# A change to a kernel

A Trainium2 kernel in Tile. Each change is traced through the code before it is run; then its result is given, and at the end why.

## The inputs

From the reference program:

~~~python
D_MODEL = 2048
BATCH = 1
SEQ = 256
DEPTH = 1
DEC_BATCH = 8
DEC_SEQ = 1
PAST_LEN = 2048
PAGE_SIZE = 128
HEAD_DIM = 64
ATT_WIDTH = D_MODEL // 2
N_Q_HEADS = ATT_WIDTH // HEAD_DIM
N_KV_HEADS = 4
GQA_GROUP = N_Q_HEADS // N_KV_HEADS
KV_WIDTH = N_KV_HEADS * HEAD_DIM
RWKV_WIDTH = D_MODEL - ATT_WIDTH
RWKV_HEADS = RWKV_WIDTH // HEAD_DIM
WINDOW = 128
BLOCK = 128
N_BUCKETS = 32
MAX_DISTANCE = 128
DECAY_LORA = 64
AAA_LORA = 64
GATE_LORA = 128
D_FF = 5504
ATT_COLS = ATT_WIDTH + 2 * KV_WIDTH
SHIFT_COLS = 3 * RWKV_WIDTH + DECAY_LORA + AAA_LORA + GATE_LORA
IN_COLS = ATT_COLS + SHIFT_COLS
RMS_EPS = 1e-5
GN_EPS = 64e-5
FFN_RES = 0.5
kernel_name = "hymba_swa_sink_rwkv7_macaron_step"
~~~

The reference program's inputs, by name, type and shape:

~~~text
x_prompt: float32 [1, 256, 2048]
x_sample: float32 [8, 1, 2048]
cache_k: float32 [1, 8, 128, 4, 64]
cache_v: float32 [1, 8, 128, 4, 64]
state_wkv: float32 [1, 8, 16, 64, 64]
state_shift: float32 [1, 8, 3328]
rel_bias: float32 [32, 16]
ffn1_norm: float32 [1, 2048]
ffn1_w_gate: float32 [1, 2048, 5504]
ffn1_w_up: float32 [1, 2048, 5504]
ffn1_w_down: float32 [1, 5504, 2048]
mix_norm: float32 [1, 2048]
w_in: float32 [1, 2048, 4864]
attn_sinks: float32 [1, 16]
shift_mu: float32 [1, 3328]
decay_w0: float32 [1, 1024]
decay_w2: float32 [1, 64, 1024]
aaa_a0: float32 [1, 1024]
aaa_a2: float32 [1, 64, 1024]
gate_g2: float32 [1, 128, 1024]
key_k: float32 [1, 1024]
key_a: float32 [1, 1024]
bonus_r_k: float32 [1, 16, 64]
ln_x_w: float32 [1, 1024]
ln_x_b: float32 [1, 1024]
w_out: float32 [1, 2048, 2048]
ffn2_norm: float32 [1, 2048]
ffn2_w_gate: float32 [1, 2048, 5504]
ffn2_w_up: float32 [1, 2048, 5504]
ffn2_w_down: float32 [1, 5504, 2048]
final_norm: float32 [2048]
~~~

## The kernel

This version passes the check below. Parts that the changes do not touch are left out, as marked.

~~~python
import math
from contextlib import ExitStack, nullcontext
import numpy as np
import concourse.bass as bass
import concourse.tile as tile
from concourse import mybir
F32 = mybir.dt.float32
F32R = mybir.dt.float32r
AF = mybir.ActivationFunctionType
ALU = mybir.AluOpType
AX = mybir.AxisListType
P = 128
NP = 256
NB = 8
T = NP + NB
D = 2048
KD = 16
FF = 5504
NF = 43
NPAIR = 8
NSH = 26
NIN = 38
HALF = (slice(0, 64), slice(64, 128))
PARTS = [8, 7, 7, 7, 7, 7]
BATCH = [2, 2, 2, 2]
CH, NRAW, NHL = 4, 6, 4
NACC, NM = 3, 5
NH, NQ, NT, NLD = 16, 8, 16, 8
ROW = 320
NWARM = 11
NGM, NKR, NUV, NTT, NBT = 10, 5, 3, 2, 5
LAG = (8, 8, 5, 8)
P1 = (1, 3, 1, 1)
P2 = (2, 4, 1, 1)
TURN = 4
HOP = 3
NSTEP = 3
DWAIT = (11, 13, 13, 7)
PW = (2, 1, 3, 3, 9)
PZ = (2, 4, 2, 4)
PX = (1, 2, 1, 1)
DL = 2
XA = 3
ROWS = ((0, 96), (96, 96), (192, 72))
ALPHA = math.exp(-0.5)
LKV = 26
AHEAD = [*range(3, 20), *range(26, 30)]
SEQ = [('b', 0), ('b', 1), ('b', 2), ('kv', 0), ('kv', 1), ('kv', 2), ('kv', 3), ('q', 0), ('q', 1), ('q', 2), ('q', 3), ('b', 3), ('q', 4), ('q', 5), ('q', 6), ('q', 7)]
PASS = [[0, 1, 2, 3], [8, 9, 10, 11, 12, 13, 14, 15], [4, 5, 6, 7]]
VG1, VGM, VG2, VGF = 0, 16, 32, 48
VMU, VKK, VKA, VA0, VW0, VRK, VLW, VLB, VSK, VSD = 64, 90, 98, 106, 114, 122, 130, 138, 146, 162
NVEC = 163
CID, CBO, CCM, CMK = 0, 128, 256, 384
def body(tc, I, O):
    nc = tc.nc
    V, A, G, TE, SP = nc.vector, nc.scalar, nc.gpsimd, nc.tensor, nc.sync
    cnt = [0]
    big = [None]
    def uid(s):
        cnt[0] += 1
        return f"{s}{cnt[0]}"
    def tt(e, out, a, b, op):
        return e.tensor_tensor(out=out, in0=a, in1=b, op=op)
    def stt(out, a, s, b, op0, op1):
        return V.scalar_tensor_tensor(out=out, in0=a, scalar=s, in1=b, op0=op0, op1=op1)
    def ts(e, out, a, s1, op0, s2=None, op1=None):
        k = {} if op1 is None else dict(op1=op1)
        e.tensor_scalar(out=out, in0=a, scalar1=s1, scalar2=s2, op0=op0, **k)
    def act(out, in_, f, **k):
        return A.activation(out=out, in_=in_, func=f, **k)
    def bc(ap, shape):
        return ap.broadcast_to(list(shape))
    def mm(out, lhsT, rhs, start=True, stop=True, **k):
        return TE.matmul(out, lhsT, rhs, start=start, stop=stop, **k)
    def behind(i):
        tc.add_manual_dep(i.ins, big[0].ins.name, mybir.DependencyInfo(mybir.DependencyClass.NoSync, mybir.DependencyReason.SCHED_ONLY))
        return i
    tasks = []
    def tick(hold=()):
        for g in list(tasks):
            if g not in hold and next(g, tasks) is tasks:
                tasks.remove(g)
    def drain(only, hold=()):
        while any(g in only for g in tasks):
            tick(hold)
    def spawn(g):
        tasks.append(g)
        return g
    def pause(n):
        for _ in range(n):
            yield
    with ExitStack() as ctx:
        cp = ctx.enter_context(tc.tile_pool(name="cp", bufs=1))
        sp = ctx.enter_context(tc.tile_pool(name="sp", bufs=1))
        wp = ctx.enter_context(tc.tile_pool(name="wp", bufs=1))
        pp = ctx.enter_context(tc.tile_pool(name="pp", bufs=1, space=bass.MemoryType.PSUM))
        dp = ctx.enter_context(tc.tile_pool(name="dp", bufs=1, space=bass.MemoryType.DRAM))
        cur = [None]
        def blk(tag, n, dt=F32):
            t = sp.tile([P, n * ROW + (16 if tag == "e" else 0)], dt, tag=tag, bufs=1, name=uid(tag))
            return [t[:, j * ROW:j * ROW + T] for j in range(n)]
        def pairs(*rows):
            return [(t[j], t[j - 1]) for t in rows for j in range(len(t) - 1, 0, -2)]
        def tmp(shape=(P, T), dt=F32):
            pool, n = cur[0]
            return pool.tile(list(shape), dt, tag="t", bufs=n, name=uid("t"))
        def acc():
            return pp.tile([P, 512], F32, tag="acc", bufs=NACC, name=uid("acc"))
        def mp():
            return pp.tile([P, 512], F32, tag="m", bufs=NM, name=uid("m"))
        def chunk(src, n, e, ahead=True):
            w = n * P
            with tc.high_priority() if ahead else nullcontext():
                raw = wp.tile([P, CH * P], F32, tag="raw", bufs=NRAW, name=uid("raw"))
                hi = wp.tile([P, CH * P], F32R, tag="hi", bufs=NHL, name=uid("hi"))
                lo = wp.tile([P, CH * P], F32R, tag="lo", bufs=NHL, name=uid("lo"))
                SP.dma_start(raw[:, :w], src)
                A.copy(hi[:, :w], raw[:, :w])
                tt(e, lo[:, :w], raw[:, :w], hi[:, :w].bitcast(F32), ALU.subtract)
            return hi, lo
        def gemm(ps, src, xs, step=None, rng=None, ahead=True, ready=None, kept=None):
            n = len(xs)
            for k0 in range(0, n, CH):
                k1 = min(n, k0 + CH)
                if rng and k0 not in rng:
                    continue
                hi, lo = kept if kept and k1 == n else ready or chunk(src[:, k0 * P:k1 * P], k1 - k0, V, ahead)
                for k in range(k0, k1):
                    xh, xl = xs[k]
# ... lines 130 to 135 left out
        vec = cp.tile([P, NVEC], F32, name="vec")
        C = cp.tile([P, 512], F32, name="C")
        ss = cp.tile([P, NSH, NB], F32, name="ss")
        ones = cp.tile([P, P], F32, name="ones")
        G.memset(ones, 1.0)
        eps = cp.tile([P, 2], F32, name="eps")
# ... lines 142 to 147 left out
        def vc(i):
            return vec[:, i:i + 1]
        class Norm:
            def __init__(self, col, to=None, sq=None, most=2, gains=None):
                self.gains = vec[:, col:col + KD] if gains is None else gains
                self.most, self.xs, self.sums = most, [], [[], []]
                self.to, self.sq, self.free = to, sq, []
            def split(self, x, pin=False):
                k = len(self.xs)
                g = self.gains[:, k:k + 1]
                hi, lo = self.to[k]
                keep = tc.keep_in_program_order if pin else lambda i: i
                ins = keep(act(hi, x, AF.Copy, scale=g))
                keep(stt(lo, x, g, hi.bitcast(F32), ALU.mult, ALU.subtract))
                self.xs.append((hi, lo))
                return ins
            def square(self, x, e=0, pin=False):
                if not (self.sums[0] or self.sums[1] or self.free):
                    self.free = list(self.sq)
                sq = self.free.pop(0)
                keep = tc.keep_in_program_order if pin else lambda i: i
                if e:
                    keep(tt(V, sq, x, x, ALU.mult))
                else:
                    keep(act(sq, x, AF.Square))
                self.sums[e].append(sq)
# ... lines 174 to 178 left out
            def rstd(self, r):
                ps = mp()
                p = self.sums[0] + self.sums[1]
                for i, q in enumerate(p):
                    mm(ps[:, :T], ones, q, i == 0, i == len(p) - 1)
                act(r, ps[:, :T], AF.Sqrt, scale=1.0 / D, bias=eps[:, 0:1])
                V.reciprocal(r, r)
                return r
        def early(pi):
            keep = tc.keep_in_program_order
            if pi == 1:
                keep(A.dma_start(vec, I["vec"]))
                keep(A.dma_start(C, I["cst"]))
                keep(A.dma_start(ss, I["shs"]))
        copies = [(n, c, b) for n, c in (("ks", "ck"), ("vs", "cv")) for b in range(NB)]
        def copy_one():
            n, c, b = copies.pop()
            tc.keep_in_program_order(A.dma_start(O[n][b, 0:127, :], I[c][b, 1:128, :]))
        def hblock(nf):
            h = cur[0][0].tile([P, max(PARTS), 2, ROW], F32R, tag="h", bufs=2, name=uid("h"))
            return [(h[:, k, 1, :T], h[:, k, 0, :T]) for k in reversed(range(nf))]
        def ffn(nrm, xr, gu, dn, nxt, load, begin=None, side=None, ready=None, end=None):
            rstd = None
            f0 = 0
            for pi, nf in enumerate(PARTS):
# ... lines 204 to 208 left out
                if first:
# ... lines 210 to 213 left out
                    for k0 in range(0, KD, CH):
# ... lines 215 to 217 left out
                        for i, ps in enumerate(banks):
                            with tc.issue_after(at.ins) if begin and k0 == 0 < i else nullcontext():
                                gemm(ps, gu[i // 2, i % 2], xs, rng=(k0,), ahead=False, ready=ready)
                            ready = None
                            if i >= len(banks) - CH and k0 + CH < KD:
                                load(k0 + CH + i - len(banks) + CH)
                    for f in range(n0):
                        raw = [tmp(), tmp()]
                        V.tensor_copy(raw[0], banks[2 * f][:, :T])
                        A.copy(raw[1], banks[2 * f + 1][:, :T])
                        late.append((f, *raw))
                for f in range(f0 + n0 if first else f0, f0 + nf):
                    pgu = [acc(), acc()]
                    if first and f == n0:
                        sq = iter(range(KD))
                        def step():
                            for k in [x for _, x in zip(range(2), sq)]:
                                nrm.square(xr[k], k % 2, True)
                    else:
                        step = None
                    if begin and pi and copies:
# ... lines 239 to 247 left out
                    now = [late.pop()]
                    for _ in range(len(late) if last else min(len(late), 2 if first and f == n0 + 1 else 1)):
                        now.append(late.pop(0))
                    for j, pg, pu in now:
                        E = V if last else G
# ... lines 253 to 259 left out
                        hi, lo = hs[j - f0]
                        A.copy(hi, u)
                        tt(E, lo, u, hi.bitcast(F32), ALU.subtract)
                if pi == len(PARTS) - 1:
                    nrm.xs = None
# ... lines 265 to 274 left out
        def split_early(fp):
# ... lines 276 to 278 left out
            while todo or raw or parts:
                if parts:
                    to, both = parts.pop()
                    for d, x in zip(to, both):
                        keep(SP.dma_start(d, x.bitcast(F32) if len(d.shape) == 2 else x.bitcast(F32).rearrange("p (k c) -> p k c", k=2)))
                if raw:
                    to, x = raw.pop()
                    hi, lo = (fp.tile([P, CH * P], F32R, tag=n, bufs=2, name=uid(n)) for n in ("eh", "el"))
                    keep(A.copy(hi, x))
                    keep(tt(V, lo, x, hi.bitcast(F32), ALU.subtract))
                    parts.append((to, (hi, lo)))
                if todo:
                    src, to = todo.pop(0)
                    x = fp.tile([P, CH * P], F32, tag="er", bufs=2, name=uid("er"))
                    keep(SP.dma_start(x, src))
                    raw.append((to, x))
                yield
        def first_ffn(n2):
            def load(k0):
                return n1.split(xr[k0], True)
            def nxt(o):
                n2.split(xr[o])
                n2.square(xr[o])
                A.dma_start(xsp[o], xr[o])
            with tc.tile_pool(name="f1", bufs=1) as fp:
                cur[0] = (fp, NH)
                x0 = fp.tile([P, KD + T], F32, name="x0")
# ... lines 306 to 311 left out
                for e, j0, j1 in ((A, 1, 2), (SP, 2, 4)):
                    xg = fp.tile([P, j1 - j0, T], F32, name=uid("x"))
                    e.dma_start(xg, I["xT"][:, j0:j1, :])
                    xr += [xg[:, j] for j in range(j1 - j0)]
                def more(q):
                    xg = fp.tile([P, 4, T], F32, tag="x", bufs=3, name=uid("x"))
                    tc.keep_in_program_order(A.dma_start(xg, I["xT"][:, q * 4:q * 4 + 4, :]))
                    xr.extend(xg[:, j] for j in range(4))
# ... lines 320 to 322 left out
        def dec_state(fp, XR):
# ... lines 324 to 326 left out
            def bj(i):
                return bc(XR[:, i:i + 1, :], shp)
            for k in range(64 // n):
                r = slice(k * n, k * n + n)
                S, t1, t2 = (fp.tile(list(shp), F32, tag="sd", bufs=9, name=uid("sd")) for _ in range(3))
                SP.dma_start(S, I["st"][:, r, :])
                yield
                keep(tt(V, t1, bc(XR[:, 3, r].unsqueeze(2), shp), bj(4), ALU.mult))
                keep(tt(V, S, S, bj(1), ALU.mult))
                keep(tt(V, t2, bc(XR[:, 0, r].unsqueeze(2), shp), bj(2), ALU.mult))
                keep(tt(V, S, S, t2, ALU.subtract))
                keep(tt(V, S, S, t1, ALU.add))
                yield
                SP.dma_start(O["wkvs"][:, r, :], S)
        def mixing(n2, n3, XD, XR):
            with tc.tile_pool(name="mx", bufs=1) as mx:
                cur[0] = (mx, NT)
                return mixing_body(mx, n2, n3, XD, XR)
        def mixing_body(mx, n2, n3, XD, XR):
            def fix(shape, name):
                return mx.tile(list(shape), F32, name=name)
            def ring(shape, tag, bufs):
                return mx.tile(list(shape), F32, tag=tag, bufs=bufs, name=uid(tag))
            def load(src, shape):
                t = ring(shape, "ld", NLD)
                SP.dma_start(t, src)
                return t
            ident, bo, cm = C[:, CID:CID + P], C[:, CBO:CBO + P], C[:, CCM:CCM + P]
            msk = C[:, CMK:CMK + P]
            keep = fix((P, NP), "keep")
            G.memset(keep, 1.0)
            G.memset(keep.rearrange("p (c t) -> p c t", c=4)[:, :, 0:1], 0.0)
# ... lines 359 to 361 left out
            PJ = [fix((P, 268), f"pj{i}") for i in range(3)]
# ... lines 363 to 377 left out
            scr = [dp.tile([BATCH[b] * 16, 1024], F32, tag=f"sa{b}", name=f"sa{b}") for b in range(nbat)]
# ... lines 379 to 381 left out
            def fetch(i):
                if i >= len(AHEAD):
                    return
                if not early:
                    early[None] = sp.tile([P, 8 * ROW], F32, tag="o", bufs=1, name=uid("o"))
                x = early[None][:, 16 + i % 2 * 8 * P:16 + (i % 2 + 1) * 8 * P]
                with tc.high_priority():
                    SP.dma_start(x.rearrange("p (e c) -> p e c", e=2), kept[i])
                early[AHEAD[i]] = [x[:, e * CH * P:(e + 1) * CH * P].bitcast(F32R) for e in range(2)]
            def win(t):
                ps = acc()
                if t + 1 == AHEAD[0] or t in AHEAD:
                    fetch(AHEAD.index(t) + 1 if t in AHEAD else 0)
                gemm(ps, I["win"][t], n2.xs, tick, kept=early.get(t))
                if not have[0]:
                    n2.rstd(rs)
                    have[0] = True
                return ps
            def shifted(t, d):
                ps = win(t)
                pj = PJ[t % 3]
                with tc.high_priority():
                    tt(V, pj[:, 1:1 + T], ps[:, :T], rs, ALU.mult)
                G.tensor_copy(shc[:, t, :], pj[:, NP:NP + NB + 1])
                act(d[:, :NP], pj[:, 0:NP], AF.Copy, scale=vc(VMU + t))
                A.copy(d[:, NP:], ss[:, t, :])
                stt(d, pj[:, 1:1 + T], nmu[:, t:t + 1], d, ALU.mult, ALU.add)
                return d
            lor = blk("e", 2, F32R)
            gate = [mx.tile([P, T], F32R, name=f"gate{i}") for i in range(2)]
            def parts(src):
                return [load(src[:, e], (P, 256)).bitcast(F32R) for e in range(2)]
            class Batch:
                pass
            def c4(x):
                return x[:, :NP].rearrange("p (c t) -> p c t", c=4)
            def prep(p, bt, k, xrr, xk, xv):
                lw = parts(low[:, p])
# ... lines 420 to 434 left out
                W, Wi = tmp((P, 4, 65)), tmp((P, 4, 64))
                V.tensor_tensor_scan(Wi.rearrange("p c t -> p (c t)"), keep, sg[:, :NP], 0.0, ALU.mult, ALU.add)
                G.memset(W[:, :, 0:1], 1.0)
                act(W[:, :, 1:65], Wi, AF.Exp, scale=-ALPHA)
                act(Wi, Wi, AF.Exp, scale=ALPHA)
                tc.keep_in_program_order(act(XD[:, 1, p, :], sg[:, NP:T], AF.Exp, scale=-ALPHA))
                G.tensor_copy(wc[:, p, :], W[:, :, 64])
                yield from pause(PW[1])
# ... lines 443 to 450 left out
                BK, KR = ring((P, 4, 3, 64), "bk", 2), ring((P, 3, 4, 64), "kr", NKR)
# ... lines 452 to 456 left out
                tt(V, BK[:, :, 1, :], c4(kx), Wi, ALU.mult)
                ts(G, XD[:, 6, p, :], kk[:, NP:T], 0.5, ALU.mult)
                for i, src in ((2, b), (3, xv), (4, kx), (5, xrr)):
                    G.tensor_copy(XD[:, i, p, :], src[:, NP:T])
                dq = rk[:, T:].rearrange("p (s b) -> p s b", s=2)
                tt(G, XD[:, 7, p, :], XD[:, 1, p, :], XD[:, 5, p, :], ALU.mult)
                tt(G, dq, XD[:, 2:5:2, p, :], bc(XD[:, 5:6, p, :], (P, 2, NB)), ALU.mult)
                vp = mp()
                for tb in range(2):
                    TE.transpose(vp[:, tb * P:(tb + 1) * P], xv[:, tb * P:(tb + 1) * P], ident)
                for e in range(2):
                    for h in range(2):
                        A.copy(bt.UV[HALF[1 - h], e:4:2, k, HALF[h]],
                               vp[HALF[e], :256].rearrange("p (c t) -> p c t", c=2)[:, :, HALF[h]])
                yield from pause(PW[2])
# ... lines 472 to 475 left out
                tt(V, bv, bps[:, :T], xv, ALU.mult)
                A.copy(rk[:, T:], bps[:, T:T + 2 * NB])
                bt.near += 1
                yield from pause(PX[0])
                while bt.near < bt.n:
                    yield
                gps = [mp(), mp()]
                for c in range(4):
                    for h in range(2):
                        r = HALF[h]
                        mm(gps[h][:, c * P:(c + 1) * P], BK[r, c, h:h + 2, :], KR[r, 0:2, c, :])
                for h in range(2):
                    gm = ring((P, 4, P), "gm", NGM)
                    bt.Gm[k][h] = gm
                    tt(V, gm, gps[h].rearrange("p (c t) -> p c t", c=4), bc(msk.unsqueeze(1), (P, 4, P)), ALU.mult)
                    for blk in range(2):
                        x = blk * 32
                        SP.dma_start(
                            scr[bt.i].rearrange("(h b k c) (s t) -> h b k s c t", h=2, b=2, c=4, s=32)[h, blk, k],
                            gm[h * 64 + x:h * 64 + x + 32, :, x:x + 32])
                    if h:
                        st = [load(I["sT"][p, :, 4 * i:4 * i + 4], (P, 4, 64)) for i in range(2)]
                    yield
                kp = mp()
                for tb in range(2):
                    TE.transpose(kp[:, tb * P:(tb + 1) * P], KR[:, 0, 2 * tb:2 * tb + 2, :], ident)
                for e in range(2):
                    for h in range(2):
                        A.copy(KR[HALF[h], 0, e:4:2, :],
                               kp[HALF[e], :256].rearrange("p (c t) -> p c t", c=2)[:, :, HALF[h]])
                bp = mp()
                for c in range(4):
                    TE.transpose(bp[:, c * P:(c + 1) * P], BK[:, c, 0:2, :], ident)
                bp = bp.rearrange("p (c t) -> p c t", c=4)
                BT = ring((P, 4, P), "BT", NBT)
                A.copy(BT[:, :, HALF[0]], bp[:, :, HALF[0]])
                for h in range(2):
                    A.copy(BT[HALF[h], :, HALF[1]], bp[HALF[1 - h], :, HALF[1]])
                bt.BT[k] = BT
                yield from pause(PX[1])
                gv, dps = mp(), mp()
                for i in range(NB):
                    c, g = i // 2, i % 2
                    for h in range(2):
                        r, o = HALF[h], HALF[1 - h]
                        mm(dps[r, 2 * i:2 * i + 2], st[i // 4][r, i % 4, :], XD[r, 6:8, p, i])
                        if h == g:
                            mm(gv[r, c * 64:c * 64 + 64], bt.Gm[k][h][o, c, 0:64], bt.UV[o, c, k, r])
                A.copy(KR[:, 2], gv[:, :256].rearrange("p (c t) -> p c t", c=4))
                dv = dps[:, 0:16].rearrange("p (b s) -> p s b", s=2)
                A.copy(XD[:, 0, p, :], dv[:, 0])
                tt(G, dq, dq, XD[:, 0:4:3, p, :], ALU.mult)
                tt(V, dq[:, 0], dv[:, 1], dq[:, 0], ALU.subtract)
                tt(G, XD[:, 7, p, :], dq[:, 0], dq[:, 1], ALU.add)
                yield
                bt.left -= 1
            def newbatch(i):
                bt = Batch()
                n = BATCH[i]
                bt.i, bt.n, bt.left, bt.p0, bt.near = i, n, n, sum(BATCH[:i]), 0
                bt.KR, bt.bv = [None] * n, [None] * n
                bt.Gm = [[None, None] for _ in range(n)]
                bt.BT = [None] * n
                bt.UV = ring((P, 4, n, P), "uv", NUV)
                return bt
            def chain(bt):
                n = bt.n
                while bt.left:
                    yield
                nr = n * 16
                ng = P // nr
                nj = 32 // ng
                X = ring((ng * nr, 32, 32), "X", 1)
                Y = ring((ng * nr, nj, 32), "Xt", 1)
                SP.dma_start(X.rearrange("p s t -> p (s t)"), bc(scr[bt.i].unsqueeze(1), (nr, ng, 1024)))
                for g in range(ng):
                    SP.dma_start(Y.rearrange("(r g) j t -> g r j t", g=ng)[g],
                                 scr[bt.i].rearrange("r (j g t) -> g r j t", g=ng, t=32)[g])
                TT = ring((P, n * 4, 64), "TT", NTT)
                for h in range(2):
                    G.memset(TT[h * 64 + 32:h * 64 + 64, :, 0:32], 0.0)
                yield from pause(DWAIT[bt.i])
                for s in range(1, 31):
                    m, w = -(-s // ng), 31 - s
                    t = ring((ng * nr, m, w), "st", 2)
                    shp = (ng * nr, m, w)
                    keep = behind if s == 1 else lambda i: i
                    keep(tt(V, t, bc(X[:, s:s + 1, s + 1:], shp), bc(Y[:, :m, s:s + 1], shp), ALU.mult))
                    tt(V, Y[:, :m, s + 1:], Y[:, :m, s + 1:], t, ALU.add)
                    if s % NSTEP == 0:
                        yield
                YT = X[:, 0:nj, :]
                V.transpose(YT, Y)
                W, PT = ring((P, n, 3, 64), "W", 1), ring((P, n, 3, 64), "PT", 1)
                TN = PT.rearrange("p k c t -> p (k c t)")[:, :n * 128].rearrange("p (m t) -> p m t", t=32)
                tt(V, TN.rearrange("p m (j g) -> p m j g", g=ng), YT.rearrange("p j (m g) -> p m j g", g=ng),
                   bc(unit.rearrange("p (j g) -> p j g", g=ng).unsqueeze(1), (P, n * 4, nj, ng)), ALU.add)
                V.transpose(TT[:, :, 32:64], TN)
                for h in range(2):
                    x = h * 64
                    V.transpose(TT[x:x + 32, :, 0:32], TN[x:x + 32])
                yield from pause(LAG[bt.i])
                ps = mp()
                for k in range(n):
                    for c in range(4):
                        for h in range(2):
                            j = k * 4 + c
                            mm(ps[h * 64 + 32:h * 64 + 64, j * 32:j * 32 + 32],
                               bt.Gm[k][h][h * 64:h * 64 + 32, c, 32:64], TN[h * 64:h * 64 + 32, j, :])
                zs = W.rearrange("p k c t -> p (k c t)")[:, :n * 128].rearrange("p (m t) -> p m t", t=32)
                for h in range(2):
                    r = slice(h * 64 + 32, h * 64 + 64)
                    A.copy(zs[r], ps[r, :n * P].rearrange("p (c t) -> p c t", t=32))
                yield from pause(PZ[bt.i])
                ps = mp()
                for j in range(4 * n):
                    for h in range(2):
                        r = slice(h * 64 + 32, h * 64 + 64)
                        mm(ps[h * 64:h * 64 + 32, j * 32:j * 32 + 32], zs[r, j, :], TT[r, j, 32:64])
                for h in range(2):
                    r = slice(h * 64, h * 64 + 32)
                    A.copy(TT[r, :, 32:64], ps[r, :n * P].rearrange("p (c t) -> p c t", t=32))
                yield from pause(P1[bt.i])
                uv = bt.UV
                N = ring((P, n, 4, 64), "N", 1)
                ub, wb = mp(), mp()
                for k in range(n):
                    for c in range(4):
                        x = (k * 4 + c) * 64
                        for h in range(2):
                            r, o = HALF[h], HALF[1 - h]
                            mm(ub[o, x:x + 64], TT[r, k * 4 + c, :], bt.KR[k][r, 2, c, :])
                            if c:
                                mm(wb[r, x:x + 64], TT[r, k * 4 + c, :], bt.KR[k][r, 0, c, :])
                v = wb[:, :n * 256].rearrange("p (k c t) -> p k c t", k=n, c=4)
                A.copy(W, v[:, :, 1:4, :])
                v = ub[:, :n * 256].rearrange("p (k c t) -> p c k t", k=n, c=4)
                for h in range(2):
                    (A.copy, V.tensor_copy)[h](uv[HALF[h], :, :, HALF[h]], v[HALF[1 - h]])
                yield from pause(P2[bt.i])
                pb, gb = mp(), mp()
                for k in range(n):
                    for c in range(1, 4):
                        x = (k * 3 + c - 1) * 64
                        for h in range(2):
                            r, o = HALF[h], HALF[1 - h]
                            mm(pb[o, x:x + 64], W[r, k, c - 1, :], bt.BT[k][r, c, r])
                            mm(gb[r, x:x + 64], W[r, k, c - 1, :], bt.Gm[k][h][r, c, 64:128])
                v = pb[:, :n * 192].rearrange("p (k c t) -> p k c t", k=n, c=3)
                for h in range(2):
                    r = HALF[h]
                    tt(V, PT[r], v[HALF[1 - h]], bc(ident[r, r].unsqueeze(1).unsqueeze(1), (64, n, 3, 64)), ALU.add)
                v = gb[:, :n * 192].rearrange("p (k c t) -> p k c t", k=n, c=3)
                for k in range(n):
                    tt(V, bt.KR[k][:, 1, 1:4, :], v[:, k], bt.KR[k][:, 1, 1:4, :], ALU.add)
                pN, pY = mp(), mp()
                for k in range(n):
                    for c in range(4):
# ... lines 634 to 637 left out
                for k in range(n):
                    for c in range(4):
                        x = (k * 4 + c) * 64
                        for h in range(2):
                            mm(pY[HALF[1 - h], x:x + 64], bt.Gm[k][h][:, c, 64:128], uv[:, c, k, HALF[h]],
                               k + c == 0, c == 0, skip_group_check=True)
                tt(V, N, pN[:, :n * 256].rearrange("p (k c t) -> p k c t", k=n, c=4),
                   bc(wc[:, bt.p0:bt.p0 + n, :].unsqueeze(3), (P, n, 4, 64)), ALU.mult)
                yield from pause(PX[3])
                S = N[:, :, 0, :]
                for c in range(1, 4):
# ... lines 649 to 658 left out
                    S = Sn
# ... lines 660 to 667 left out
            def turned():
                yield from pause(TURN)
                ps, xt = mp(), mp()
                for i in range(5):
                    TE.transpose((ps, xt)[i > 3][0:64, i % 4 * P:i % 4 * P + P], XD[:, i, :, :], ident)
                yield
                for h in range(2):
                    A.copy(XR[HALF[h], 0:4], ps[0:64].rearrange("p (c t) -> p c t", c=4)[:, :, HALF[h]])
                    A.copy(XR[HALF[h], 4], xt[0:64, HALF[h]])
                yield
            def gnorm(bt, pY, N, g2s):
                n = bt.n
                n4, nd = 4 * n, n * NB
                y, yc = (x.rearrange("p (s t) -> p s t", t=64) for x in (pY[:, :n * NP], N.rearrange("p k c t -> p (k c t)")))
                yd = XD[:, 7, bt.p0:bt.p0 + n, :].rearrange("p k b -> p (k b)")
                r = ring((P, n4 + nd), "yr", 1)
                m = r[:, :n4]
                V.tensor_reduce(out=m, in_=y, op=ALU.add, axis=AX.X)
                stt(yc, bc(m.unsqueeze(2), (P, n4, 64)), -1.0 / 64, y, ALU.mult, ALU.add)
                dps = mp()
                mm(dps[:, :nd], cm, yd)
                sq = ring((P, n * NP + nd), "ysq", 1)
                act(sq[:, n * NP:], dps[:, :nd], AF.Square)
                act(sq[:, :n * NP], yc.rearrange("p s t -> p (s t)"), AF.Square)
                yield from pause(PW[3])
                mm(dps[:, nd:2 * nd], bo, sq[:, n * NP:])
                act(r[:, n4:], dps[:, nd:2 * nd], AF.Sqrt, scale=1.0 / 64, bias=eps[:, 1:2])
                V.tensor_reduce(out=m, in_=sq[:, :n * NP].rearrange("p (s t) -> p s t", t=64), op=ALU.add, axis=AX.X)
                act(m, m, AF.Sqrt, scale=1.0 / 64, bias=eps[:, 1:2])
                V.reciprocal(r, r)
                tt(V, yc, yc, bc(m.unsqueeze(2), (P, n4, 64)), ALU.mult)
                tt(V, sq[:, :nd], dps[:, :nd], r[:, n4:], ALU.mult)
                yield from pause(HOP)
                tp = mp()
# ... lines 702 to 704 left out
                for k in range(n):
# ... lines 706 to 710 left out
                    mm(gp[:, :T], g2s[1][:, c], gate[0], False, True)
                    o4, b4 = (x[:, :NP].rearrange("p (q e t) -> p q e t", q=2, e=2) for x in (o, bt.bv[k]))
                    t4 = tp[:, k * NP:(k + 1) * NP].rearrange("p (q g t) -> p q g t", q=2, g=2)
                    for e in range(2):
                        for h in range(2):
                            r = HALF[h]
                            stt(o4[r, :, e, :], t4[HALF[e], :, 1 - h, :], vc(VLW + p)[r], b4[r, :, e, :], ALU.mult, ALU.add)
                    stt(o[:, NP:], sq[:, k * NB:(k + 1) * NB], vc(VLW + p), bt.bv[k][:, NP:], ALU.mult, ALU.add)
                    stt(o, o, vc(VLB + p), gp[:, :T], ALU.add, ALU.mult)
                    mixed[p] = o
            kT, Vt = [None] * 2, [None] * 2
            dkv = fix((P, 2, 2, NB), "dkv")
            kvn = [None] * 2
            def kvtask(w, p, xs):
                for h in range(2):
                    r = HALF[h]
                    A.dma_start(O[("kp", "vp")[w]][p, r], xs[h % len(xs)][r, P:NP])
                    G.tensor_copy(dkv[r, w, p, :], xs[h % len(xs)][r, NP:T])
                yield
                x = xs[0]
                tp = mp()
                TE.transpose(tp[0:8, 256:384], dkv[:, w, p, :], ident)
                if w:
                    for tb in range(2):
                        TE.transpose(tp[:, tb * P:(tb + 1) * P], x[:, tb * P:(tb + 1) * P], ident)
                    Vt[p] = kvb[4 + p][:, :256].rearrange("p (c t) -> p c t", c=2)
                    A.copy(Vt[p], tp[:, :256].rearrange("p (c t) -> p c t", c=2))
                if p == 0:
                    kvn[w] = tmp((8, 256))
                A.copy(kvn[w][:, p * P:(p + 1) * P], tp[0:8, 256:384])
                if p:
                    A.dma_start(O[("ks", "vs")[w]][:, 127, :], kvn[w])
            def softmax(s, mxv, sinks, n):
                nm, sm, es = (ring((P, 4), "st" + x, 6) for x in "abc")
                ts(V, nm[:, :n], mxv[:, :n], -1.0, ALU.mult)
                for j in range(n):
# ... lines 747 to 752 left out
                for j in range(n):
                    if j < 2:
                        ts(V, s[j], s[j], sm[:, j:j + 1], ALU.mult)
                    else:
                        act(s[j], s[j], AF.Copy, scale=sm[:, j:j + 1])
            def attend(t, q):
                p = t // 4
                G.tensor_copy(qd[:, p, :, t % 4], q[:, NP:T])
                bs = [load(I["bias"][(2 * p + h) * 4 + t % 4], (P, 256)) for h in range(2)]
                yield
                spp = [mp(), mp()]
                hold = lambda i: i
                for a, b, n in ((0, P, NP), (NP, 0, P)):
                    for h in (1, 0):
                        r = HALF[h]
                        hold(mm(spp[h][:, a:a + n], q[r, b:b + P], kT[p][r, 0:n]))
                        hold = tc.keep_in_program_order
                sc = [(tmp((P, 256)), tmp((P, P))) for h in range(2)]
                mxv = ring((P, 4), "mxv", 6)
                for h, sps in enumerate(spp):
                    s1, s0 = sc[h]
                    head = (2 * p + h) * 4 + t % 4
                    for s, a, b, j in ((s1, sps[:, 0:256], bs[h], 0), (s0, sps[:, 256:384], bs[h][:, P:256], 1)):
                        V.tensor_tensor_reduce(out=s, in0=a, in1=b, op0=ALU.add, op1=ALU.max, scale=1.0,
                                               scalar=vc(VSK + head), accum_out=mxv[:, 2 * h + j:2 * h + j + 1])
                softmax([x for y in sc for x in y], mxv, [vc(VSK + (2 * p + h) * 4 + t % 4) for h in range(2)], 4)
                yield
                yield from pause(PW[4])
                for s1, s0 in sc:
                    tp = mp()
                    TE.transpose(tp[:, 0:P], s0, ident)
                    TE.transpose(tp[:, P:2 * P], s1[:, 0:P], ident)
                    TE.transpose(tp[:, 2 * P:3 * P], s1[:, P:256], ident)
                    A.copy(s1, tp[:, 0:256])
                    V.tensor_copy(s0, tp[:, 256:384])
                yield
                pt = sc
                op = mp()
                hold = lambda i: i
                for i, a in ((0, 0), (1, P)):
                    for h in (1, 0):
                        r = HALF[h]
                        hold(mm(op[r, a:NP], Vt[p][:, i, r], pt[h][i], i == 0, i == 1))
                        hold = tc.keep_in_program_order
                A.copy(q[:, :NP], op[:, :NP])
                mixed[8 + t] = q
            sd = fix((P, P), "sd")
            odv = [None]
            qbs = [fix((P, NB, 2, 4), f"qb{p}") for p in range(2)]
            def dec_scores(p):
                yield
                qb = qbs[p]
                G.memset(qb, 0.0)
                for h in range(2):
                    r = HALF[h]
                    G.tensor_copy(qb[r, :, h, :], qd[r, p])
                for b in range(0, NB, 4):
                    kcs = [load(I["kc"][p, b // 2 + i], (P, 2, P)) for i in range(2)]
                    yield from pause(DL)
                    if b == 0:
                        sps = mp()
                        sv = sps[:, :64].rearrange("p (h x) -> p h x", h=2)
                    for j in range(4):
                        x = (b + j) * 4
                        for r in HALF:
                            mm(sv[r, :, x:x + 4], kcs[j // 2][:, j % 2, r], qb[:, b + j])
                A.copy(sd.rearrange("p (h x) -> p h x", h=2)[:, :, p * 32:p * 32 + 32], sv)
            def dec_attend(att, scores):
                while any(g in tasks for g in scores):
                    yield
                st = sd
                pr = qbs[0].rearrange("p b h i -> p (b h i)").rearrange("p (a b i) -> p a b i", a=2, i=4)
                for p in range(2):
                    tt(G, pr[:, p], qd[:, p], bc(dkv[:, 0, p, :].unsqueeze(2), (P, NB, 4)), ALU.mult)
                yield
                s2 = mp()
                TE.transpose(s2[:, 0:P], st, ident)
                for h in range(2):
                    r = HALF[h]
# ... lines 832 to 842 left out
                TE.transpose(tp[:, 0:P], s[:, 0:P], ident)
                pt = sd
                A.copy(pt, tp[:, 0:P])
                pn = mp()
                mm(pn[:, 0:P], ones, dg)
# ... lines 848 to 855 left out
                op = mp()
                ov, pv = (x[:, :P].rearrange("p (h x) -> p h x", h=2) for x in (op, pt))
                cvs = [load(I["cv"][b], (P, 256)) for b in range(2)]
                yield
# ... lines 860 to 876 left out
            for r, x in zip(HALF, lor):
                A.copy(x[0:64], la[r])
                tt(V, x[64:128], la[r], x[0:64].bitcast(F32), ALU.subtract)
            sgl = shifted(1, tmp())
            act(sgl, sgl, AF.Tanh, scale=0.5)
            ts(G, sgl, sgl, 0.5, ALU.mult, 0.5, ALU.add)
            A.copy(gate[0], sgl)
            tt(V, gate[1], sgl, gate[0].bitcast(F32), ALU.subtract)
            bat, att, bts, scores = [], [], [], []
            ob = None
            for kind, i in SEQ:
# ... lines 888 to 897 left out
                elif kind == "kv":
                    w, p = i // 2, i % 2
                    ps = win(LKV + i)
                    if w:
                        xs = (tmp(),)
                        with tc.high_priority():
                            tt(V, xs[0], ps[:, :T], rs, ALU.mult)
                    else:
                        xs = (kvb[p],)
                        kT[p] = xs[0]
                        with tc.high_priority():
                            tt(V, xs[0], ps[:, :T], rs, ALU.mult)
                    spawn(kvtask(w, p, xs))
                else:
                    ps = win(LKV + 4 + i)
                    ob = ob or blk("o", 8)
# ... lines 914 to 923 left out
            for o in range(XA):
                SP.dma_start(xr[o], xsp[o])
            def split(i, to):
                hi, lo = to
                n = T if i < 8 else NP
                A.copy(hi[:, :n], mixed[i][:, :n])
                tt((G, V)[i % 2], lo[:, :n], mixed[i][:, :n], hi[:, :n].bitcast(F32), ALU.subtract)
                mixed[i] = (hi, lo)
            def need(ks):
                return [g for i, g in enumerate(bat) if any(k // 2 == i for k in ks)] + (att[:8] if max(ks) > 7 else [])
            k0 = 0
            late = []
            more = blk("e", 2, F32R)
            n3.to = pairs(blk("y", 8, F32R))
            for pi, ks in enumerate(PASS):
                drain(need(ks))
                if ks[0] > 7:
                    late.append(blk("kv", 6, F32R))
                to = pairs(*(late + [xs4[1], more] if ks[0] > 7 else xs4[:1]))
                with tc.high_priority():
                    for k, t in zip(ks, to):
                        split(k, t)
                if ks[0] > 7:
                    drain(att)
                    with tc.high_priority():
                        for k in ks:
                            hi, lo = mixed[k]
                            src = odv[0][:, (k - 8) // 4, :, k % 4]
                            A.copy(hi[:, NP:], src)
                            tt((G, V)[k % 2], lo[:, NP:], src, hi[:, NP:].bitcast(F32), ALU.subtract)
                for o in range(KD):
                    if not pi and o + XA < KD:
# ... lines 956 to 965 left out
            drain(list(tasks))
            n3.to += pairs(blk("o", 8, F32R), *late, xs4[1], more)
            return xr
        def second_ffn(n3, xr, XR):
            fin = Norm(VGF, most=3)
            def load(k):
                if k >= CH:
                    n3.split(xr[k], True)
            with tc.tile_pool(name="f2", bufs=1) as fp:
                cur[0] = (fp, NH)
                ys = [fp.tile([P, 4, T], F32, tag="y", bufs=4, name=uid("y")) for _ in range(4)]
                rt = fp.tile([P, 48], F32, name="rt")
                sq = fp.tile([P, NQ, T], F32, name="sq")
                n3.sq = fin.sq = [sq[:, j] for j in range(NQ)]
                def nxt(o):
                    fin.square(xr[o])
                    if o == 0:
                        act(rt[:, 7:8], fin.sums[0][0][:, 0:1], AF.Sqrt)
                    act(ys[o // 4][:, o % 4], xr[o], AF.Copy, scale=vc(VGF + o))
                def last(ps, x):
                    a, b = slice(0, 176), slice(176, T)
                    q = fin.free.pop(0)
                    u, w = fin.sums[0]
                    tt(G, w, w, u, ALU.add)
                    stt(x[:, a], ps[:, a], 0.5, x[:, a], ALU.mult, ALU.add)
                    stt(x[:, b], ps[:, b], 0.5, x[:, b], ALU.mult, ALU.add)
                    tt(V, q[:, b], x[:, b], x[:, b], ALU.mult)
                    act(q[:, a], x[:, a], AF.Square)
                    fin.sums[0] = [w, q]
                    act(ys[3][:, 3], x, AF.Copy, scale=vc(VGF + KD - 1))
# ... lines 996 to 1003 left out
                def sums(i):
                    for j, (c, n) in enumerate(ROWS):
                        keep(mm(sm[0:n, j:j + 1], p[i][:, c:c + n], ones[:, 0:1], i + j == 0, i == 1, skip_group_check=True))
                def turns(k):
                    for _ in range(k):
                        j, o = todo.pop(0)
                        c, n = ROWS[j]
                        keep(TE.transpose(turn[j][0:n, o * P:o * P + P], ys[2][:, o, c:c + n], ident))
                def spread(to):
                    for j, (c, n) in enumerate(ROWS):
                        keep(TE.transpose(to[:, c:c + n], bc(rt[0:n, j:j + 1], (n, P)), ident[0:n, 0:n]))
                sums(0)
                turns(5)
# ... lines 1017 to 1020 left out
                yt = fp.tile([P, 3, 512], F32, name="yt")
# ... lines 1022 to 1032 left out
                SP.dma_start(o, y)
                A.copy(rb, again[:, :T])
                r, x, y, o = ends[2]
                act(y, x, AF.Copy, scale=r)
# ... lines 1037 to 1042 left out
        low = dp.tile([P, NPAIR + len(BATCH), 2, 256], F32, tag="low", name="low")
        kept = dp.tile([len(AHEAD), P, 2, CH * P], F32, tag="kept", name="kept")
        xsp = [dp.tile([P, T], F32, tag=f"xsp{o}", name=f"xsp{o}") for o in range(KD)]
# ... lines 1046 to 1049 left out
        with tc.tile_pool(name="dx", bufs=1) as dx:
            XD = dx.tile([P, 8, NPAIR, NB], F32, name="XD")
            XR = dx.tile([P, 5, 64], F32, name="XR")
            second_ffn(n3, mixing(n2, n3, XD, XR), XR)
OUTS = dict(yT=(P, 12, T), yt=(T, 512), kp=(2, P, P), vp=(2, P, P), ks=(NB, P, 256), vs=(NB, P, 256),
            wkvp=(NPAIR, P, 64), wkvs=(P, 64, 64), sh=(P, NSH, NB + 1))
def _sources():
    att, o = 1536, []
    t = lambda s: np.arange(s, s + P)
    o += [t(att + 3072), t(att + 3200)]
    for p in range(8):
        o += [t(att + j * 1024 + p * P) for j in range(3)]
    o += [t(1024), t(1152), t(1280), t(1408)]
    for q in range(8):
        o.append(_qcols(q))
    return np.concatenate(o)
def _qcols(t):
    p, i = t // 4, t % 4
    return np.concatenate([np.arange(h * 64, h * 64 + 64) for h in (8 * p + i, 8 * p + 4 + i)])
def _buckets():
    n = np.arange(0, 129)
    large = 16 + (np.log(np.maximum(n, 1) / 16.0) / math.log(8.0) * 16).astype(np.int64)
    return np.where(n < 16, n, np.minimum(large, 31))
def layout(i):
# ... lines 1074 to 1082 left out
    a["win"] = c(i["w_in"][0][:, cols].reshape(KD, P, NIN, P).transpose(2, 1, 0, 3).reshape(NIN, P, D))
    rows = np.concatenate([1024 + k * P + np.arange(P) if k < 8 else _qcols(k - 8) for ks in PASS for k in ks])
    a["wout"] = c(i["w_out"][0][rows].reshape(KD, P, KD, P).transpose(2, 1, 0, 3).reshape(KD, P, D))
    v = lambda x: x.reshape(-1, P).T
# ... lines 1087 to 1114 left out
def unlay(o):
    y = o["yT"].transpose(2, 1, 0).reshape(T, 12 * P)
    y = np.concatenate([y[:, :8 * P], o["yt"], y[:, 8 * P:]], 1)
    kv = lambda x: np.ascontiguousarray(x.reshape(2, 2, 64, P).transpose(3, 0, 1, 2)).reshape(1, 1, P, 4, 64)
    wp = o["wkvp"].reshape(16, 64, 64).transpose(0, 2, 1)[None, None]
    ws = o["wkvs"].reshape(2, 8, NB, 64, 64).transpose(2, 1, 0, 3, 4).reshape(1, NB, 16, 64, 64)
    sh = np.empty((9, NSH * P), np.float32)
    sh[:, _sources()[:NSH * P] - 1536] = o["sh"].transpose(2, 1, 0).reshape(9, NSH * P)
    c = np.ascontiguousarray
    return (c(y[None, :NP]), c(y[NP:, None]), kv(o["kp"]), kv(o["vp"]), c(wp), c(sh[None, None, 0]),
            c(o["ks"].reshape(1, NB, P, 4, 64)), c(o["vs"].reshape(1, NB, P, 4, 64)), c(ws), c(sh[None, 1:]))
def kernel(**inputs):
    import concourse.bacc as bacc
    from concourse.bass_utils import run_bass_kernel_spmd
    arrays = layout({k: np.asarray(v) for k, v in inputs.items()})
    nc = bacc.Bacc("TRN2", target_bir_lowering=False, num_devices=1, dynamic_dma_scratch_size=1024)
    I = {k: nc.dram_tensor("in_" + k, v.shape, mybir.dt.from_np(v.dtype), kind="ExternalInput").ap()
         for k, v in arrays.items()}
    O = {k: nc.dram_tensor("out_" + k, s, F32, kind="ExternalOutput").ap() for k, s in OUTS.items()}
    with tile.TileContext(nc, schedule_with_timeline_sim=True) as tc:
        body(tc, I, O)
    r = run_bass_kernel_spmd(nc, [{"in_" + k: v for k, v in arrays.items()}], core_ids=[0])
    return unlay({k: np.asarray(r.results[0]["out_" + k]) for k in OUTS})
~~~

## The check

Each version is built for the chip and then run in the instruction-level simulator with its race detector on. The run must end, and the outputs must be finite and agree with the reference within bounds. A version can fail by a data race, a semaphore race, a deadlock, NaN or inf, wrong values, a read of memory that it has not written, or a refusal by the build. The simulator fills memory that was never written with NaN and refuses most reads of bytes that still belong to an earlier tile. Tile gives a tile its slot at its first write; tiles of one tag take their slots in the order in which the code first writes them, while other ready work may be reordered; a deadlock over slots is found when the kernel is built.

## Change 1, to the kernel above

~~~diff
--- before.py
+++ after.py
@@ -11,6 +11,7 @@
 AX = mybir.AxisListType
 P = 128
 NP = 256
+STRAIGHT = 6
 NB = 8
 T = NP + NB
 D = 2048
@@ -514,18 +515,26 @@
                 bt.BT[k] = BT
                 yield from pause(PX[1])
                 gv, dps = mp(), mp()
-                for i in range(NB):
-                    c, g = i // 2, i % 2
+                dvs = [x.rearrange("p (b s) -> p s b", s=2) for x in (dps[:, 0:16], gv[:, 256:272])]
+                def token(i, swap):
                     for h in range(2):
-                        r, o = HALF[h], HALF[1 - h]
-                        mm(dps[r, 2 * i:2 * i + 2], st[i // 4][r, i % 4, :], XD[r, 6:8, p, i])
-                        if h == g:
-                            mm(gv[r, c * 64:c * 64 + 64], bt.Gm[k][h][o, c, 0:64], bt.UV[o, c, k, r])
+                        r = HALF[h]
+                        mm(dvs[swap][HALF[h ^ swap], :, i], st[i // 4][r, i % 4, :], XD[r, 6:8, p, i])
+                for i in range(STRAIGHT):
+                    token(i, 0)
+                    if i < 4:
+                        for h in (1, 0):
+                            r, o = HALF[h], HALF[1 - h]
+                            mm(gv[r, i * 64:i * 64 + 64], bt.Gm[k][h][o, i, 0:64], bt.UV[o, i, k, r])
+                    else:
+                        token(i + NB - STRAIGHT, 1)
                 A.copy(KR[:, 2], gv[:, :256].rearrange("p (c t) -> p c t", c=4))
-                dv = dps[:, 0:16].rearrange("p (b s) -> p s b", s=2)
-                A.copy(XD[:, 0, p, :], dv[:, 0])
+                n = STRAIGHT
+                A.copy(XD[:, 0:8:7, p, 0:n], dvs[0][:, :, 0:n])
+                for h in range(2):
+                    A.copy(XD[HALF[h], 0:8:7, p, n:NB], dvs[1][HALF[1 - h], :, n:NB])
                 tt(G, dq, dq, XD[:, 0:4:3, p, :], ALU.mult)
-                tt(V, dq[:, 0], dv[:, 1], dq[:, 0], ALU.subtract)
+                tt(G, dq[:, 0], XD[:, 7, p, :], dq[:, 0], ALU.subtract)
                 tt(G, XD[:, 7, p, :], dq[:, 0], dq[:, 1], ALU.add)
                 yield
                 bt.left -= 1
@@ -580,21 +589,27 @@
                     for c in range(4):
                         for h in range(2):
                             j = k * 4 + c
-                            mm(ps[h * 64 + 32:h * 64 + 64, j * 32:j * 32 + 32],
+                            x = h * 64 + (32, 0)[c % 2]
+                            mm(ps[x:x + 32, j * 32:j * 32 + 32],
                                bt.Gm[k][h][h * 64:h * 64 + 32, c, 32:64], TN[h * 64:h * 64 + 32, j, :])
                 zs = W.rearrange("p k c t -> p (k c t)")[:, :n * 128].rearrange("p (m t) -> p m t", t=32)
                 for h in range(2):
                     r = slice(h * 64 + 32, h * 64 + 64)
-                    A.copy(zs[r], ps[r, :n * P].rearrange("p (c t) -> p c t", t=32))
+                    for e in range(2):
+                        x = h * 64 + (32, 0)[e]
+                        A.copy(zs[r, e::2], ps[x:x + 32, :n * P].rearrange("p (c t) -> p c t", t=32)[:, e::2])
                 yield from pause(PZ[bt.i])
                 ps = mp()
                 for j in range(4 * n):
                     for h in range(2):
                         r = slice(h * 64 + 32, h * 64 + 64)
-                        mm(ps[h * 64:h * 64 + 32, j * 32:j * 32 + 32], zs[r, j, :], TT[r, j, 32:64])
+                        x = h * 64 + j % 2 * 32
+                        mm(ps[x:x + 32, j * 32:j * 32 + 32], zs[r, j, :], TT[r, j, 32:64])
                 for h in range(2):
                     r = slice(h * 64, h * 64 + 32)
-                    A.copy(TT[r, :, 32:64], ps[r, :n * P].rearrange("p (c t) -> p c t", t=32))
+                    for e in range(2):
+                        x = h * 64 + e * 32
+                        A.copy(TT[r, e::2, 32:64], ps[x:x + 32, :n * P].rearrange("p (c t) -> p c t", t=32)[:, e::2])
                 yield from pause(P1[bt.i])
                 uv = bt.UV
                 N = ring((P, n, 4, 64), "N", 1)
@@ -789,10 +804,10 @@
                 pt = sc
                 op = mp()
                 hold = lambda i: i
-                for i, a in ((0, 0), (1, P)):
+                for i, a, x, e in ((1, P, pt, 1), (0, P, pt, 0), (0, 0, pt, 2)):
                     for h in (1, 0):
                         r = HALF[h]
-                        hold(mm(op[r, a:NP], Vt[p][:, i, r], pt[h][i], i == 0, i == 1))
+                        hold(mm(op[r, a:a + P], Vt[p][:, i, r], x[h][i][:, (a if e == 0 else 0):][:, :P], e > 0, e != 1))
                         hold = tc.keep_in_program_order
                 A.copy(q[:, :NP], op[:, :NP])
                 mixed[8 + t] = q
~~~

### Trace

1. Hunks in order.
 - A constant `STRAIGHT = 6`.
 - `prep`: tokens 0 to 5 keep `dps`, and tokens 6 and 7 go to `gv[:, 256:272]` with output halves swapped. The `gv` products are issued at i = 0..3, h = 1 then 0. ACT evacuates both results into XD rows 0 and 7, and the subtraction moves from V to G.
 - `chain`, first small product: output quadrant alternates with c. Copies to `zs` split by parity.
 - `chain`, second small product: output quadrant alternates with j. Copies to TT split by parity.
 - `attend`: two products into `op` become three per head, each 128 columns wide.
 - No tag, tile, buffer count, semaphore or DMA is added.

2. `prep`, coverage of the tokens. The loop is `for i in range(STRAIGHT): token(i, 0)`. i = 0 does token 0 plus `gv` columns 0:64; i = 3 does token 3 plus `gv` 192:256. i = 4 does token 4 and `token(i + NB - STRAIGHT, 1)` = token 6; i = 5 does tokens 5 and 7. All eight are done once. `st[i // 4]` is st[1] with entries 2 and 3 for tokens 6 and 7, as before. The old `gv` loop ran c = i//2 with h = i%2, which also gave all eight (c, h) pairs.

3. Output addresses. `dvs` views 16 columns as "p (b s) -> p s b", so `[.., :, i]` is columns 2i and 2i+1, shape [64, 2]. The rhs `XD[r, 6:8, p, i]` is [64, 2] and the lhsT is [64, 64]. The straight case matches the old `dps[r, 2 * i:2 * i + 2]`. The swapped case for token 6, h = 0 writes partitions 64:128, `gv` columns 268:270; token 7 writes 270:272. `gv` is 512 fp32 wide, so columns 256:272 do not touch the products in 0:256.

4. Do two row tiles of the array now write one bank and quadrant? The Trainium skill's PSUM page says such writes from different row tiles collide, and Tile gives TensorE pairs queue order only. In `gv`, the product for h reads rows `o` and writes `r`: output 0:64 comes from rows 64:128. Swapped token h reads HALF[h] and writes HALF[1-h]: output 0:64 comes from h = 1, rows 64:128. Same row tile. For output 64:128 both come from rows 0:64. In `dps`, output r always comes from rows r. Each bank and half keeps a single row tile, which the swap was arranged for.

5. Accumulation bits. Every matmul here has the defaults start=True, stop=True, so each overwrites its own columns. A later start clears bits in the bank but not data, and nothing accumulates afterwards. This is harmless.

6. Evacuation reads. `dvs[0][:, :, 0:n]` reads columns 0:12 on 128 partitions, all written by tokens 0 to 5. `dvs[1][HALF[1 - h], :, n:NB]` reads columns 268:272 of the half that token h wrote, and stores them in HALF[h]. The halves return to the right place. Shapes are [128, 2, 6] and [64, 2, 2] on both sides. `XD[.., 0:8:7, ..]` names rows 0 and 7; stepped slices such as `0:4:3` already occur. `gv[:, :256]` is fully written before KR's copy.

7. XD row 7: is its old content still wanted? It held XD1 * XD5 and is read by the matmuls through `6:8`. All those matmuls precede the ACT copies in the text, and Tile tracks the write-after-read. Afterwards row 0 holds S·kk/2 and row 7 holds S·(w r), the old `dv[:, 1]`. Then dq is multiplied by XD rows 0 and 3, dq0 = XD7 - dq0, and XD7 = dq0 + dq1. The old operand order `dv[:, 1]` minus `dq[:, 0]` is kept. Row 6 is not altered.

8. Is G legal for the subtraction? Both inputs are now SBUF (`XD` and `dq` in `rk`), not PSUM. Consecutive Pool instructions stay on the same partitions, hence the same Q7 core, and Tile adds any wait. The name `n` is new in the printed part of `prep`; the printed lines use `bt.n`. Some lines of `prep` are left out and are not judged.

9. `chain`, first product. j = k*4 + c, so j and c have equal parity. h = 0, c = 0: x = 32, output 32:64, columns 0:32. c = 1: x = 0, output 0:32, columns 32:64. c = 3, k = 1, h = 1: j = 7, x = 64, output 64:96, columns 224:256. Evacuation with e = 0 takes x = h*64+32 and even j; e = 1 takes x = h*64 and odd j. `(32, 0)[e]` agrees with `(32, 0)[c % 2]`. n = 2 gives 8 blocks, so `e::2` has 4 on both sides.

10. Row tiles there. Both quadrants of half h are fed from rows h*64:h*64+32 only. Quadrants 0 and 1 have row tile 0, and quadrants 2 and 3 have row tile 64. No quadrant sees two row tiles. Unwritten columns (odd blocks in quadrant 1, for instance) are not read, since the copy is strided too. `zs[r]` is completely filled by the two parities before the second product.

11. Second product: x = h*64 + j%2*32, inputs from rows h*64+32:h*64+64. j = 0 goes to h*64, j = 1 to h*64+32, and j = 7 to h*64+32. The copy for e reads `h * 64 + e * 32` with blocks e::2 and writes TT[h*64:h*64+32, e::2, 32:64]. These agree. The matmuls read TT rows r in the other quadrant, so the copies do not disturb them. Both ACT copies read PSUM fp32, are legal across partitions, and start at 0, 32, 64 or 96. Each `ps` has one row tile per quadrant again. A bank changes owner only after its readers, so different mp() tiles do not mix.

12. `attend`. After the transposes, s1 holds keys 0:128 against queries 0:256, and s0 holds keys 128:256 against queries 128:256. Tuple (1, P, pt, 1): `pt[h][1][:, 0:][:, :128]` is s0, output columns 128:256, start True, stop False. Tuple (0, P, pt, 0): s1[:, 128:256], same output, start False, stop True. Tuple (0, 0, pt, 2): s1[:, 0:128], output 0:128, both True. The result equals the old sum; only the order of one addition changes.

13. Could the third start clear the second's bits too early? It would matter only between tuples one and two of the same half. All but the very first matmul pass through `tc.keep_in_program_order`, and the second accumulates over exactly the first's bytes, so it depends on it. The third comes after the second by the kept order. For h = 0 all three are kept. The third's start then clears bits, not data, and columns 128:256 stay finished. The two halves have different quadrants, so h = 0's start leaves h = 1's open group alone, and the array is used with all 128 rows. `op[:, :NP]` is fully written before the copy.

14. Slots and progress. `mp()` calls are the same in number and order, ring tags are unchanged, and no yield is moved. The extra ACT copies come after their own producers and wait on nothing later. No new cycle appears. `A.copy(KR[:, 2], ...)` and the token copies are ordered with PE on their banks by Tile.

15. Weighing. No fault was found. The riskiest new access is the swapped token in the `gv` bank, where a wrong half would give a collision of row tiles. It is closed by `dvs[swap][HALF[h ^ swap], :, i]`, which matches the rows-`o`-to-`r` layout of the `gv` products. The next riskiest is the start order in `op`, closed by the kept program order. What remains is the unseen lines of `prep` and the builder's treatment of open-ended stepped slices. The forecast is that the version will pass.

Verdict before the run: it passes the check (chance of passing: 90 in 100).

### Result

The version passed the check.

## Why change 1 passed

A near version failed with a data race:

~~~text
PsumBankConflict: PSUM bank conflict (core 0): PE WRITE(m2221_11715) and the earlier PE WRITE(m2221_11715) both use PSUM bank 4, partitions 64-95, and nothing orders them: the earlier instruction is PE instruction #6808 and engine PE is only synchronized with PE instructions through #6756. PSUM collision: two Tensor Engine matmuls from different row tiles (stationary operands at SBUF partitions 64 and 0, tiling mode 64x64) write the same PSUM bank quadrant (partitions 64-127 and 64-127) without ordering. The PE array runs different row tiles of one tiling mode concurrently; on trn2 this is NRT error 1004 (PSUM_COLLISION) at 4 or more fp32 columns per matmul and silently wrong sums at 1-2 col [cut]
~~~

From that version to this one:

~~~diff
--- before.py
+++ after.py
@@ -516,10 +516,11 @@
                 yield from pause(PX[1])
                 gv, dps = mp(), mp()
-                def token(i, to):
+                dvs = [x.rearrange("p (b s) -> p s b", s=2) for x in (dps[:, 0:16], gv[:, 256:272])]
+                def token(i, swap):
                     for h in range(2):
                         r = HALF[h]
-                        mm(dps[HALF[to[h]], 2 * i:2 * i + 2], st[i // 4][r, i % 4, :], XD[r, 6:8, p, i])
+                        mm(dvs[swap][HALF[h ^ swap], :, i], st[i // 4][r, i % 4, :], XD[r, 6:8, p, i])
                 for i in range(STRAIGHT):
-                    token(i, (0, 1))
+                    token(i, 0)
                     if i < 4:
                         for h in (1, 0):
@@ -527,11 +528,10 @@
                             mm(gv[r, i * 64:i * 64 + 64], bt.Gm[k][h][o, i, 0:64], bt.UV[o, i, k, r])
                     else:
-                        token(i + NB - STRAIGHT - 4, (1, 0))
+                        token(i + NB - STRAIGHT, 1)
                 A.copy(KR[:, 2], gv[:, :256].rearrange("p (c t) -> p c t", c=4))
-                dv = dps[:, 0:16].rearrange("p (b s) -> p s b", s=2)
                 n = STRAIGHT
-                A.copy(XD[:, 0:8:7, p, 0:n], dv[:, :, 0:n])
-                for h in range(2):
-                    A.copy(XD[HALF[h], 0:8:7, p, n:NB], dv[HALF[1 - h], :, n:NB])
+                A.copy(XD[:, 0:8:7, p, 0:n], dvs[0][:, :, 0:n])
+                for h in range(2):
+                    A.copy(XD[HALF[h], 0:8:7, p, n:NB], dvs[1][HALF[1 - h], :, n:NB])
                 tt(G, dq, dq, XD[:, 0:4:3, p, :], ALU.mult)
                 tt(G, dq[:, 0], XD[:, 7, p, :], dq[:, 0], ALU.subtract)
~~~

The place most likely to break is the swapped token in `prep`. With `r, o = HALF[h], HALF[1 - h]`, each `gv` product reads rows `o` and writes half `r`. `mm(dvs[swap][HALF[h ^ swap], :, i], ...)` with swap = 1 reads HALF[h] and writes HALF[1-h], in `gv[:, 256:272]`. In `gv`, half 0:64 is therefore written only from rows 64:128, and half 64:128 only from rows 0:64. `dps` keeps the straight tokens alone, half r from rows r.

The rule, in the message and the Trainium skill's PSUM page: matmuls from different row tiles of one tiling mode must not write one bank quadrant without ordering. Between two TensorE instructions Tile gives queue order only, which does not keep different row tiles apart.

The near version put both kinds in `dps`: `mm(dps[HALF[to[h]], ...])` with (0, 1) and then (1, 0). Straight h = 1 writes 64:128 from rows 64, swapped h = 0 writes 64:128 from rows 0. That fits "stationary operands at SBUF partitions 64 and 0" and one tile on both sides; the message names no source line, but the lines that differ in the version that passed take only this pairing out of the bank.

The near version's index, `i + NB - STRAIGHT - 4`, with STRAIGHT = 6 gives tokens 2 and 3 again, leaving 6 and 7 without a product; this version's index gives 6 and 7. That fault's own effect is not run.

The trace in hindsight. The forecast was right. Step 4 decided it: it paired output half with row tile in both banks and found one row tile per half of each, the property the near version lacks. Step 2 also closed the token count, 6 and 7 from i = 4 and 5. Step 8 set aside the left-out lines of `prep`; step 15 left open the builder's handling of stepped slices. The pass settles for this build that `0:8:7` and `e::2` are accepted and that the reused name `n` does no harm. It settles nothing about a chip.

To carry over. When small matmuls are moved to swapped output halves, list for each PSUM bank and quadrant the SBUF start partition of every stationary operand that writes it. Two different row tiles of one tiling mode there need ordering or a separate bank or quadrant, even at disjoint columns.
